# A change to a kernel

A Trainium2 kernel in raw Bass. Each change is traced through the code before it is run; then its result is given, and at the end why.

## The inputs

From the reference program:

~~~python
D_MODEL = 1024
BATCH = 1
SEQ = 1024
DEPTH = 1
DEC_BATCH = 1
DEC_SEQ = 32
PAST_LEN = 128
CHUNK = 64
HEAD_DIM = 64
CONV_DIM = 256
CONV_K = 3
FOX_HEADS = 8
FOX_DIM = FOX_HEADS * HEAD_DIM
MEM_HEADS = 4
MEM_DIM = MEM_HEADS * HEAD_DIM
N_MEM = 256
MIX_DIM = CONV_DIM + FOX_DIM + MEM_DIM
IN_COLS = 3 * CONV_DIM + 3 * FOX_DIM + FOX_HEADS + MEM_DIM
D_FF = 2816
Q_BLOCK = 128
EPS = 1e-6
F32 = jnp.float32
kernel_name = 'hybrid_streaming_conv_fox_memory_step'
_drawn_inputs = setup_inputs
def setup_inputs(seed: int = 0) -> dict:
    key = jax.random.key(seed)
    ks = jax.random.split(key, 32)
    def nrm(k, shape, scale=1.0):
        return jax.random.normal(k, shape, F32) * scale
    def gain(k, n):
        return 1.0 + 0.02 * jax.random.normal(k, (DEPTH, n), F32)
    return {
        'x_prompt': nrm(ks[0], (BATCH, SEQ, D_MODEL)),
        'x_sample': nrm(ks[1], (DEC_BATCH, DEC_SEQ, D_MODEL)),
        'cache_fox_k': nrm(ks[2], (DEPTH, DEC_BATCH, PAST_LEN, FOX_HEADS, HEAD_DIM)),
        'cache_fox_v': nrm(ks[3], (DEPTH, DEC_BATCH, PAST_LEN, FOX_HEADS, HEAD_DIM)),
        'cache_fox_logf': jax.nn.log_sigmoid(2.0 + nrm(ks[4], (DEPTH, DEC_BATCH, PAST_LEN, FOX_HEADS), 0.5)),
        'state_conv': nrm(ks[5], (DEPTH, DEC_BATCH, CONV_K - 1, CONV_DIM)),
        'cache_mem_k': nrm(ks[6], (DEPTH, DEC_BATCH, N_MEM, MEM_HEADS, HEAD_DIM)),
        'cache_mem_v': nrm(ks[7], (DEPTH, DEC_BATCH, N_MEM, MEM_HEADS, HEAD_DIM)),
        'mem_prompt': nrm(ks[8], (BATCH, N_MEM, D_MODEL)),
        'norm_ffn1': gain(ks[9], D_MODEL),
        'w_ffn1_gate': nrm(ks[10], (DEPTH, D_MODEL, D_FF), D_MODEL ** -0.5),
        'w_ffn1_up': nrm(ks[11], (DEPTH, D_MODEL, D_FF), D_MODEL ** -0.5),
        'w_ffn1_down': nrm(ks[12], (DEPTH, D_FF, D_MODEL), D_FF ** -0.5),
        'norm_mix': gain(ks[13], D_MODEL),
        'w_in': nrm(ks[14], (DEPTH, D_MODEL, IN_COLS), D_MODEL ** -0.5),
        'b_forget': 2.0 + nrm(ks[15], (DEPTH, FOX_HEADS), 0.5),
        'conv_w': nrm(ks[16], (DEPTH, CONV_K, CONV_DIM), CONV_K ** -0.5),
        'conv_b': nrm(ks[17], (DEPTH, CONV_DIM), 0.02),
        'q_norm_fox': gain(ks[18], HEAD_DIM),
        'k_norm_fox': gain(ks[19], HEAD_DIM),
        'q_norm_mem': gain(ks[20], HEAD_DIM),
        'k_norm_mem': gain(ks[21], HEAD_DIM),
        'norm_mem': gain(ks[22], D_MODEL),
        'w_mem_kv': nrm(ks[23], (DEPTH, D_MODEL, 2 * MEM_DIM), D_MODEL ** -0.5),
        'w_out': nrm(ks[24], (DEPTH, MIX_DIM, D_MODEL), MIX_DIM ** -0.5),
        'norm_ffn2': gain(ks[25], D_MODEL),
        'w_ffn2_gate': nrm(ks[26], (DEPTH, D_MODEL, D_FF), D_MODEL ** -0.5),
        'w_ffn2_up': nrm(ks[27], (DEPTH, D_MODEL, D_FF), D_MODEL ** -0.5),
        'w_ffn2_down': nrm(ks[28], (DEPTH, D_FF, D_MODEL), D_FF ** -0.5),
        'norm_final': gain(ks[29], D_MODEL),
    }
def setup_inputs(seed=0):
    import zlib
    import numpy as np
    out = dict(_drawn_inputs(seed))
    spreads = {}
    factors = {'cache_fox_logf': 33.176,
     'norm_ffn1': 4.687,
     'conv_b': 34.477,
     'q_norm_fox': 48.733,
     'k_norm_fox': 7.917,
     'q_norm_mem': 8.0,
     'k_norm_mem': 11.071,
     'norm_mem': 2.786,
     'norm_ffn2': 7.963,
     'norm_final': 8.569,
     'state_conv': 3.53}
    for name, (base, spread) in spreads.items():
        noise = np.random.default_rng([zlib.crc32(name.encode()), seed]).standard_normal(out[name].shape)
        drawn = base * np.exp(spread * noise) if base else spread * noise
        out[name] = __import__('jax').numpy.asarray(drawn.astype(out[name].dtype))
    for name, factor in factors.items():
        out[name] = (out[name] * factor).astype(out[name].dtype)
    return out
~~~

## The kernel

This version passes the check below. Parts that the changes do not touch are left out, as marked.

~~~python
import concourse.bass as bass
import concourse.mybir as mybir
from concourse.alu_op_type import AluOpType as ALU
from contextlib import ExitStack, nullcontext
F32 = mybir.dt.float32
F32R = mybir.dt.float32r
BF16 = mybir.dt.bfloat16
ACT = mybir.ActivationFunctionType
AX = mybir.AxisListType
P = 128
EPS = 1e-6
MASKED = -1e30
EXP_LN_SET = "natural_log_exp_and_others"
SILU_SET = "silu_and_others"
def hybrid_step(nc, i, o):
    D = i["x_prompt"].shape[2]
    SEQ = i["x_prompt"].shape[1]
    DEC = i["x_sample"].shape[1]
# ... lines 19 to 23 left out
    FH = i["b_forget"].shape[1]
    FOX = FH * HD
    MEM = i["w_mem_kv"].shape[2] // 2
    T = SEQ + DEC
    KT = D // P
    PAIR = P // HD
    CHUNKS = [(0, 384), (384, 384), (768, T - 768)]
    CN = 384
    TILES = [(t * P, min(P, T - t * P)) for t in range((T + P - 1) // P)]
    NT = len(TILES)
# ... lines 34 to 39 stand in the diff
    Q0 = 3 * CONV
    K0, V0, FG0 = Q0 + FOX, Q0 + 2 * FOX, Q0 + 3 * FOX
    QM0 = FG0 + FH
    SCALE = float(HD) ** -0.5
    ctx = ExitStack()
    with ctx:
        def sb(name, shape, dt=F32, scope=ctx):
            return scope.enter_context(nc.sbuf_tensor(name, shape, dt))
        def sem(name):
            return ctx.enter_context(nc.semaphore(name))
        PS = ctx.enter_context(nc.psum_tensor("banks", [P, 8 * 512], F32))
        def bank(b, n, rows=P):
            return PS[0:rows, 512 * b:512 * b + n]
        raw = sb("w_raw", [P, 4, KT * P])
# ... lines 54 to 59 left out
        whi = sb("w_hi", [P, 4, KT * P], F32R)
        wlo = sb("w_lo", [P, 4, KT * P], F32R)
        ident = sb("ident", [P, P])
        onesD = sb("ones_over_d", [P, P])
# ... lines 64 to 68 left out
        gain = sb("gains", [P, 4, KT])
# ... lines 70 to 80 left out
        HH, HL = (HH0, HH1), (HL0, HL1)
        FT = sb("hforms_f32", [P, 2, 8, QC], F32, g1)
# ... lines 83 to 94 left out
        ca = sb("m1", [P, QC], F32, g1)
# ... lines 96 to 101 left out
        VO = sb("v_and_ones", [P, NT + 1, PAIR, P], F32, ax)
        ktok = sb("k_by_token", [P, NT, P], F32, ax)
        ax.close()
        xT = sb("xT", [P, KT, T])
        g2 = ExitStack()
        xtokb = sb("x_by_token_b", [P, NT - 5, D], F32, g2)
        g2.close()
        g2 = ExitStack()
        sq2 = sb("ffn_squares", [P, 2, KT, QC], F32, g2)
        sb("rest_of_forms1", [P, 14 * 4 * QC - KT * T - 2 * KT * QC], F32, g2)
# ... lines 112 to 120 stand in the diff
        hl = sb("h_lo", [P, KT, T], F32R, ms_)
        mixf = sb("mix_f32", [P, T], F32, ms_)
        sqs = ExitStack()
        sqe = sb("first_squares", [P, 2, KT, QC], F32, sqs)
# ... lines 125 to 129 left out
        nsq = sb("norm_squares", [P, KT, CN], F32, n1s)
        nsum = sb("norm_sum", [P, CN], F32, n1s)
        nr0 = sb("norm_r0", [P, CN], F32, n1s)
        nrm = sb("norm_rstd", [P, CN], F32, n1s)
# ... lines 134 to 162 left out
        PRT = sb("probsT", [P, 4, 512], F32, xs)
# ... lines 164 to 181 left out
        act_rows = nc.dram_tensor("act_rows", (2 * NF, P, T), F32, kind="Internal").ap()
# ... lines 183 to 189 left out
        def semaphores(tag, names):
            return {n: sem(f"{tag}_{n}") for n in names.split()}
        x0 = semaphores("x0", "loaded0 loaded1 loaded2 turned copied_lo copied_hi")
        FFN = semaphores("ffn", "gate_loaded up_loaded gate_sums up_sums gate_hi up_hi gate_lo up_lo gate_sums_lo "
                         "up_sums_lo gate_done up_done gate_m1 up_m1 gate_c up_c silu prod stored forms forms_hi forms_lo "
# ... lines 195 to 201 stand in the diff
        A = semaphores("att", "ck_loaded cv_loaded minusF_loaded proj squares sums rough nrm vcopied cturned past khi kdve "
                       "qhi qlo tturned tcopied scores smax mturned mcopied keyed expd pv rough_sum mixed stored")
        s_init = sem("attention_constants")
        MIX = semaphores("mix", "stored loaded0 loaded1 loaded2 hi lo")
# ... lines 206 to 208 left out
        fin = semaphores("final", "turned dve act gain stored_a stored_b stored_c")
        row_stored = (fin["stored_a"], fin["stored_b"], fin["stored_c"])
# ... lines 211 to 213 left out
        NG = len(ATTEND)
# ... lines 215 to 222 left out
        def split3(eng, out, w_hi, w_lo, x_hi, x_lo, first, last, added=False):
            eng.matmul(out, w_hi, x_hi, start=first, stop=False, skip_group_check=added)
            eng.matmul(out, w_hi, x_lo, start=False, stop=False, skip_group_check=added)
            return eng.matmul(out, w_lo, x_hi, start=False, stop=last, skip_group_check=added)
# ... lines 227 to 229 left out
        PBANK = {"fox": [0, 1, 2, 3, 4, 5, 0, 1, 7], "mem": [0, 1, 2, 3, 4]}
        NORMED = {k: [n for n, u in enumerate(PROJ[k]) if u[0] != "v"] for k in PROJ}
        SUMS_IN = {"fox": {n: n - 1 for n in range(1, 7)}, "mem": {n: n - 1 for n in range(1, 5)}}
# ... lines 233 to 313 left out
        MBANK = 0
# ... lines 315 to 323 left out
        CHAIN = [0, 1, 2, 0, 1, 2, 1]
        XG = [(0, 1, 2), (3, 4), (5, 6, 7, 8)]
        XBANK = [0, 2, 0, 2, 0, 2, 0, 2, 0]
        LEAD = 8
# ... lines 328 to 330 left out
        NU, NS = NF + LEAD, 2 * NF
# ... lines 332 to 345 left out
        FLAT = [(p[0], p[2]) for p in PRODUCTS[0] + PRODUCTS[1]]
# ... lines 347 to 354 left out
        def slots(small, more, first, n):
# ... lines 356 to 365 stand in the diff
        def f_dves(r):
            return sum(3 + len(ts) for ts in FRUNS[:r])
        def f_done(t):
            return f_dves(FRUN[t]) + 3 + t - FRUNS[FRUN[t]][0] + 1
        def f_cols(r, first):
            c = 8 * (r % 2) + first
            return tiny[:, c:c + len(FRUNS[r])]
        def squares_of(n, c):
            return (sqe if n else FT)[:, c] if c < 2 else sq2[:, c - 2]
        def rstd_of(n, s, w):
            return nre[:, s:s + w] if n and s + w <= HALF else nr[:, s:s + w]
        def sums_of(which, u):
# ... lines 378 to 385 stand in the diff
                for t in XG[c]:
                    s, n = TILES[t]
                    src = xp[s:s + n, :] if t < PT else xsm[:, :]
# ... lines 389 to 413 left out
            def second_half(n, kk):
                sp.wait_ge(FFN["spilled1"], 16 * n + 16)
                if kk:
# ... lines 417 to 435 stand in the diff
                    gate_read(NU * n + NU - 1)
                elif p == 2:
                    up_read(NU * n + NU - 1)
                sp.dma_start(raw[:, e % 4, :].rearrange("p (j n) -> p j n", j=2),
                             WD[n][2 * p * P:2 * p * P + 2 * P, 512 * dh:512 * dh + 512].rearrange("(j p) n -> p j n", p=P))\
                  .then_inc(FFN[f"wd_loaded{e % 4}"], 16)
            def ffn_loads(n):
                end = NU * n + NU
                for u in range(NU * n, end):
                    if (u - NU * n) in (2, 4, 6):
# ... lines 446 to 452 left out
                    if u == end - 1:
                        for p in range(4):
                            load_acts(n, 0, p)
# ... lines 456 to 474 stand in the diff
                        sp.dma_start(gain[:, n, :], i[name][0].rearrange("(k p) -> p k", p=P)).then_inc(s_small, 16)
                    for n, name in enumerate(("q_norm_fox", "k_norm_fox", "q_norm_mem", "k_norm_mem")):
# ... lines 477 to 499 left out
            def load_mixer(v):
# ... lines 501 to 503 left out
                if v:
# ... lines 505 to 517 stand in the diff
                sp.dma_start(wfr[:, :, :], cols(w_in, FG0, FH)).then_inc(fg["wloaded"], 16)
# ... lines 519 to 553 left out
            def store_tokens(g):
# ... lines 555 to 559 left out
                dst = o[f"{kind}_k_prompt"][0, 0].rearrange("(t p) h d -> p t (h d)", p=P)
                sp.dma_start(dst[:, :, c:c + P], ktok[:, 0:nt, :]).then_inc(A["stored"], 16)
                if kind == "fox":
                    dst = o["fox_k_sample"][0, 0].rearrange("p h d -> p (h d)")
                    sp.dma_start(dst[:, c:c + P], ktok[0:DEC, PT, :]).then_inc(A["stored"], 16)
                sp.wait_ge(A["tcopied"], upto(NTT, g + 1))
                dst = o[f"{kind}_v_prompt"][0, 0].rearrange("(t p) h d -> p t (h d)", p=P)
                for j in range(PAIR):
                    sp.dma_start(dst[:, :, c + HD * j:c + HD * j + HD], VO[:, 0:nt, j, half_rows(j)])\
                      .then_inc(A["stored"], 16)
                    if kind == "fox":
                        sample = o["fox_v_sample"][0, 0].rearrange("p h d -> p (h d)")
                        sp.dma_start(sample[:, c + HD * j:c + HD * j + HD], VO[0:DEC, PT, j, half_rows(j)])\
                          .then_inc(A["stored"], 16)
# ... lines 574 to 581 stand in the diff
            sp.wait_ge(fg["dve"], 10)
            sp.dma_start(negF_rows, FN[:, :]).then_inc(fg["stored"], 16)
            sp.wait_ge(fg["stored"], 16)
            sp.wait_ge(fg["turned"], 1)
# ... lines 586 to 625 left out
            sp.wait_ge(OUT["lo"], KT)
            load_up(NU)
            sp.wait_ge(OUT["resid"], 24)
            for z in (1, 0):
# ... lines 630 to 642 stand in the diff
            sp.wait_ge(fg["stored"], 48)
        @block.gpsimd
        def _(pool):
            pool.memset(ident[:, :], 0.0).then_inc(s_const, 1)
# ... lines 647 to 659 left out
            pool.affine_select(out=maskb[:, :], in_=maskb[:, :], compare_op=ALU.is_ge, fill=MASKED, base=0,
# ... lines 661 to 669 stand in the diff
            ffn(0)
            def w_lo(v, b):
                pool.wait_ge(W["hi"], 3 * v + b + 1)
                s = w_slot(v, b)
                pool.tensor_tensor(wlo[:, s, :], raw[:, b, :], whi[:, s, :].bitcast(F32), ALU.subtract)\
                    .then_inc(W["lo"], 1)
# ... lines 676 to 686 left out
                    pool.tensor_copy(whi[:, w_slot(v, b), :], raw[:, b, :]).then_inc(W["hi"], 1)
# ... lines 688 to 728 left out
        def _(act):
# ... lines 730 to 736 left out
            def norm_squares(n, c, ready, ks=(0, KT)):
                s, w = CHUNKS[c]
                ready(c)
                if c - 1 in DVE_SUMS[n]:
                    act.wait_ge(NORM[n]["sums"], sums_before(n, c))
                elif c:
                    act.wait_ge(NORM[n]["mean"], c)
                r = slice(*ks)
                a = act.activation(nsq[:, r, 0:w], xT[:, r, s:s + w], ACT.Square)
                if ks[1] == KT:
                    a.then_inc(NORM[n]["squares"], 1)
            def rough(sem_, at, ms, r0):
                act.activation(r0, ms, ACT.Ln, bias=epsc[0:ms.shape[0], 0:1]).then_inc(sem_, 1)
                act.wait_ge(sem_, at + 1)
                act.activation(r0, r0, ACT.Exp, scale=-0.5).then_inc(sem_, 1)
# ... lines 752 to 760 stand in the diff
                act.wait_ge(N["dve"], 11 * c)
                rough(N["rough"], 2 * c, bank(MBANK + c, w), nr0[:, 0:w])
# ... lines 763 to 768 left out
            def norm(n, ready):
                norm_hi(n, 0, range(0, 3))
                norm_squares(n, 1, ready, (0, 4))
                norm_hi(n, 0, range(3, 5))
                norm_squares(n, 1, ready, (4, KT))
                norm_hi(n, 0, range(5, KT))
                norm_squares(n, 2, ready)
                for c in (1, 2):
                    norm_rough(n, c)
                    norm_hi(n, c, range(KT))
# ... lines 779 to 825 left out
            def half_squares(n, c, ready):
                ready(c)
                s = QC * c
                act.activation(squares_of(n, c), xT[:, :, s:s + QC], ACT.Square).then_inc(FNORM["squares"], 1)
            def half_rough(n, c):
# ... lines 831 to 850 stand in the diff
                    if p:
                        act.wait_ge(f["up_done"], 7 * (NS * n + NS) - (0, 3, 1, 0)[p])
# ... lines 853 to 858 stand in the diff
                half_squares(n, 1, ready)
# ... lines 860 to 889 left out
                for w, (which, u, s, z, b0, first, last) in enumerate(PRODUCTS[n]):
# ... lines 891 to 906 left out
                    if w in FORMS_AT:
                        forms_hi(n, 1, FORMS_AT.index(w))
# ... lines 909 to 928 stand in the diff
                x_copy(t)
            def x_ready(c):
                act.wait_ge(x0["copied_lo"], 5 if c < 2 else NT)
                act.wait_ge(x0["copied_hi"], 5 if c < 2 else NT)
            ffn(0, x_ready, lambda: None, lambda: None)
# ... lines 934 to 946 stand in the diff
                    col = s - CHUNKS[c][0] + 512 * cbank(it, 3 * c)
                    act.wait_ge(L["proj"], 9 * it + 3 * c + 1)
                    act.activation(cu[:, s:s + w], PS[:, col:col + w], ACT.Copy).then_inc(L["act"], 1)
# ... lines 950 to 1129 left out
            for b in range(4, KT):
                mix_hi(b)
# ... lines 1132 to 1150 stand in the diff
                s, n = TILES[t]
                dve.wait_ge(x0["turned"], 2 * t + 2)
                dve.tensor_copy(xT[:, 4:8, s:s + n],
                                bank(XBANK[t] + 1, 512).rearrange("p (k n) -> p k n", k=4)[:, :, 0:n])\
                   .then_inc(x0["copied_hi"], 1)
            def rstd(sem_, at, ms, r0, r):
                dve.scalar_tensor_tensor(r, ms, EPS, r0, ALU.add, ALU.mult).then_inc(sem_, 1)
                dve.wait_ge(sem_, at + 1)
                dve.scalar_tensor_tensor(r, r, -0.5, r0, ALU.mult, ALU.mult).then_inc(sem_, 1)
                dve.wait_ge(sem_, at + 2)
                dve.scalar_tensor_tensor(r, r, 1.5, r0, ALU.add, ALU.mult).then_inc(sem_, 1)
                dve.wait_ge(sem_, at + 3)
            def chunk_sums(n, c):
                N, w = NORM[n], CHUNKS[c][1]
                dve.wait_ge(N["squares"], c + 1)
                for st, half in enumerate((4, 2)):
                    if st:
                        dve.wait_ge(N["sums"], 3 * c + st)
                    dve.tensor_tensor(nsq[:, 0:half, 0:w], nsq[:, 0:half, 0:w], nsq[:, half:2 * half, 0:w],
                                      ALU.add).then_inc(N["sums"], 1)
                dve.wait_ge(N["sums"], 3 * c + 2)
                if c:
                    dve.wait_ge(N["mean"], c)
                    dve.wait_ge(N["dve"], 3)
                dve.tensor_tensor(nsum[:, 0:w], nsq[:, 0, 0:w], nsq[:, 1, 0:w], ALU.add).then_inc(N["sums"], 1)
            def norm_rstd(n, c):
                N, w = NORM[n], CHUNKS[c][1]
# ... lines 1178 to 1185 stand in the diff
                if c:
                    norm_rstd(n, c)
                def lo(k):
                    dve.wait_ge(N["hi"], KT * c + k + 1)
# ... lines 1190 to 1280 left out
                dve.tensor_tensor(q[:, 0:4, :], q[:, 0:4, :], q[:, 4:8, :], ALU.add).then_inc(N["sums"], 1)
                dve.wait_ge(N["sums"], at + 1)
                dve.tensor_tensor(q[:, 0:2, :], q[:, 0:2, :], q[:, 2:4, :], ALU.add).then_inc(N["sums"], 1)
                dve.wait_ge(N["sums"], at + 2)
                dve.tensor_tensor(q[:, 4, :], q[:, 0, :], q[:, 1, :], ALU.add).then_inc(N["sums"], 1)
# ... lines 1286 to 1344 left out
            def four_forms(n):
# ... lines 1346 to 1349 left out
                forms(n, 0, 2)
                forms_lo(n, 0, 1)
# ... lines 1352 to 1377 stand in the diff
                if n:
                    half_sums(n, 0)
# ... lines 1380 to 1398 left out
                for w, (which, u, s, z, b0, first, last) in enumerate(PRODUCTS[n]):
# ... lines 1400 to 1434 left out
                    if w in FORMS_AT:
                        forms_sums(n, 1, FORMS_AT.index(w), 0)
# ... lines 1437 to 1454 stand in the diff
            dve.wait_ge(s_small, 16 * (3 + 4 * PAIR + 5))
            dve.tensor_scalar(hgain[:, 4:5], hgain[:, 0:1], SCALE, None, ALU.mult).then_inc(s_smallc, 1)
            dve.tensor_scalar(hgain[:, 5:6], hgain[:, 2:3], SCALE, None, ALU.mult).then_inc(s_smallc, 1)
# ... lines 1458 to 1530 left out
                dve.tensor_tensor(hl[:, b, :], src, hh[:, b, :].bitcast(F32), ALU.subtract).then_inc(MIX["lo"], 1)
# ... lines 1532 to 1635 left out
                mix_lo(b)
# ... lines 1637 to 1656 stand in the diff
            def x_turn(t):
                s, n = TILES[t]
# ... lines 1659 to 1663 left out
                for k in range(KT):
                    b = 512 * (XBANK[t] + k // 4) + P * (k % 4)
                    mm = pe.transpose(PS[:, b:b + n], x_tokens(t, n)[:, k * P:(k + 1) * P], ident[0:n, 0:n])
# ... lines 1667 to 1702 left out
            def pair_product(n, which, u, s, z, b0, by_block):
# ... lines 1704 to 1719 left out
                def part(q, kk):
# ... lines 1721 to 1723 left out
                    mm = split3(pe, bank(b0 + CHAIN[q], QC), w_hi[:, 0, ks], w_lo[:, 0, ks], HH[z][:, q, kk, :],
# ... lines 1725 to 1735 left out
                for q in range(3 if by_block else 0, 7):
# ... lines 1737 to 1784 stand in the diff
            for c in range(2):
# ... lines 1786 to 1791 left out
            def forget_gates():
                pe.wait_ge(fg["wsplit"], 6)
                for c, (s, w) in enumerate(CHUNKS):
                    consumed(ITER["conv"] - 1, c + 1)
                    for k in range(KT):
                        mm = split3(pe, bank(5 + c, w), wfh[:, k, :], wfl[:, k, :], hh[:, k, s:s + w],
# ... lines 1798 to 1808 left out
                    pe.wait_ge(CONVS["dve"], 16 * it + 4 * p + (1 if b == 1 else 4))
# ... lines 1810 to 1816 stand in the diff
                        if it == 0 and b == 1 and c == 0:
# ... lines 1818 to 2074 left out
            for first in (0, 4):
# ... lines 2076 to 2078 left out
                if first == 0:
                    for c in range(2):
# ... lines 2081 to 2096 stand in the diff
    import numpy as np
    import concourse.bacc as bacc
# ... lines 2099 to 2119 left out
~~~

## The check

Each version is built for the chip and then run in the instruction-level simulator with its race detector on. The run must end, and the outputs must be finite and agree with the reference within bounds. A version can fail by a data race, a semaphore race, a deadlock, NaN or inf, wrong values, a read of memory that it has not written, or a refusal by the build. The simulator fills memory that was never written with NaN and refuses most reads of bytes that still belong to an earlier tile.

## Change 1, to the kernel above

~~~diff
--- before.py
+++ after.py
@@ -34,6 +34,7 @@
     PT = SEQ // P
     NF = DFF // (2 * P)
     HALF, QC = T // 2, T // 4
+    DC, DW = 3, T // 3
     NI = 2 * NF
     KEYS = SEQ + PAST + DEC
     U0, C0, B0 = 0, CONV, 2 * CONV
@@ -112,9 +113,14 @@
         g3 = ExitStack()
         xtoka = sb("x_by_token_a", [P, 5, D], F32, g3)
         g3.close()
-        aca = sb("acts_a", [P, 7, 2, 2, HALF], F32R, g2)
-        astg = sb("acts_f32", [P, 4, 2, HALF], F32, g2)
-        acb = sb("acts_b", [P, 4, 2, 2, HALF], F32R, g2)
+        aca = sb("acts_a", [P, 10, 2, 2, DW], F32R, g2)
+        sb("rest_of_forms0", [P, 14 * 4 * QC - 40 * DW], F32, g2)
+        astg = sb("acts_f32", [P, 4, 2, DW], F32, g2)
+        sb("rest_of_forms_f32", [P, 16 * QC - 8 * DW], F32, g2)
+        acb = sb("acts_b", [P, 1, 2, 2, DW], F32R, g2)
+        sb("rest_of_norm", [P, T + 2 * HALF - 4 * DW], F32, g2)
+        yst = sb("y_by_token", [P, 3, D], F32, g2)
+        gfin = sb("final_gain", [P, D], F32, g2)
         g2.close()
         ms_ = ExitStack()
         hh = sb("h_hi", [P, KT, T], F32R, ms_)
@@ -195,7 +201,7 @@
                          "spilled0 spilled1 again back act_loaded0 act_loaded1 act_loaded2 act_loaded3 act_hi act_lo "
                          "wd_loaded0 wd_loaded1 wd_loaded2 wd_loaded3 wd_hi wd_lo down_done down_out resid")
         FNORM = semaphores("ffn_norm", "squares sums mean rough dve")
-        NORM = {1: semaphores("norm", "squares sums mean taken rough dve hi lo")}
+        NORM = {1: semaphores("norm", "squares sums mean rough dve hi lo")}
         fg = semaphores("forget", "wloaded wsplit proj dve act past turned copied stored")
         W = semaphores("w_mixer", "loaded hi lo")
         CONVS = semaphores("conv", "proj stored state_loaded act dve")
@@ -356,10 +362,16 @@
             if first >= 8:
                 return more[:, first - 8:first - 8 + n, :]
             return small[:, :, :].rearrange("p a (h n) -> p (a h) n", n=4 * P)[:, first:first + n, :]
-        GROUPS = [(z, dh) for z in range(2) for dh in range(2)]
-        DBANK = [6, 7, 0, 1, 2, 3, 4, 5]
-        FRUNS = [(0,), (1, 2), (3, 4), (5, 6), (7, 8)]
-        FBANK = [6, 0, 2, 4]
+        GROUPS = [(c, dh) for c in range(DC) for dh in range(2)]
+        NE = len(GROUPS) * NF
+        DBANK = [[6, 7, 0, 1], [2, 4, 5, 3]]
+        LASTG = len(GROUPS) - 1
+        FRUNS = [(0, 1), (2, 3), (4,), (5,), (6,), (7, 8)]
+        FEARLY = 3
+        FBANK = [6, 0, 6, 0, 6, 0, 2, 4, 6]
+        FBEFORE = {t: max([u for u in range(t) if FBANK[u] == FBANK[t]], default=None) for t in range(NT)}
+        FINAL_AT = [(LASTG, 5), (LASTG, 9), (LASTG, 10)]
+        FINAL_TURN = {1: (0, 1), 5: (2, 3), 8: (4,)}
         FRUN = {t: r for r, ts in enumerate(FRUNS) for t in ts}
         def f_acts(r):
             return sum(len(ts) + 2 for ts in FRUNS[:r])
@@ -378,8 +390,8 @@
             return SSE if which == "gate" and u == NU else SS
         def x_tokens(t, n):
             return xtoka[0:n, t, :] if t < 5 else xtokb[0:n, t - 5, :]
-        def acts(z_p):
-            return aca[:, z_p] if z_p < 7 else acb[:, z_p - 7]
+        def acts(p):
+            return aca[:, p] if p < 10 else acb[:, p - 10]
         @block.sync
         def _(sp):
             def load_x(c):
@@ -417,19 +429,19 @@
                     sp.wait_ge(FFN["forms"], 6 * (8 * n + 4 + kk - 1) + 2)
                 sp.dma_start(xst[:, :, :], x_spill.rearrange("p (a k) n -> p a k n", a=2)[:, :, kk, HALF:T])\
                   .then_inc(FFN["again"], 16)
-            def load_acts(n, z, p):
-                m = 2 * NF * n + NF * z + p
-                sp.wait_ge(FFN["stored"], 16 * (NS * n + NS - (0 if z else LEAD)))
-                if z or p >= 4:
+            def load_acts(n, c, p):
+                m = DC * NF * n + NF * c + p
+                sp.wait_ge(FFN["stored"], 16 * (NS * n + NS - (0 if c else LEAD)))
+                if c or p >= 4:
                     sp.wait_ge(FFN["act_lo"], m - 3)
                 elif p == 0:
                     sp.wait_ge(FFN["forms_lo"], 8 * n + 8)
                 sp.dma_start(astg[:, m % 4, :, :],
-                             act_rows[2 * p:2 * p + 2, :, HALF * z:HALF * z + HALF].rearrange("j p n -> p j n"))\
+                             act_rows[2 * p:2 * p + 2, :, DW * c:DW * c + DW].rearrange("j p n -> p j n"))\
                   .then_inc(FFN[f"act_loaded{m % 4}"], 16)
             def load_down(n, g, p):
-                z, dh = GROUPS[g]
-                e = 4 * NF * n + NF * g + p
+                dh = GROUPS[g][1]
+                e = NE * n + NF * g + p
                 if NF * g + p >= 4:
                     sp.wait_ge(FFN["wd_lo"], e - 3)
                 elif p == 0:
@@ -456,19 +468,31 @@
                             load_down(n, 0, p)
                     for s in range(STEP0[u], LAST[u] + 1):
                         store_act(s)
-                for g in range(4):
+                for g in range(len(GROUPS)):
                     for p in range(NF):
                         if g == 0 and p < 4:
                             continue
                         load_down(n, g, p)
                         if g == 0:
                             load_acts(n, 0, p)
-                        elif 3 <= NF * g + p - NF < NF + 3:
-                            load_acts(n, 1, NF * g + p - NF - 3)
+                        else:
+                            c, q = divmod(NF * g + p - NF - 3, 2 * NF)
+                            if 0 <= q < NF and c + 1 < DC:
+                                load_acts(n, c + 1, q)
                         if g == 0 and p == 4:
                             sp.wait_ge(FFN["up_done"], 7 * (NS * n + NS))
                             sp.wait_ge(FFN["spilled0"], 16 * n + 16)
                             sp.dma_start(xT[:, :, :], x_spill).then_inc(FFN["back"], 16)
+                        if n and (g, p) == (1, 0):
+                            sp.dma_start(gfin[:, :], i["norm_final"].broadcast_to((P, D))).then_inc(fin["gain"], 16)
+                        if n and (g, p) == (LASTG, NF - 2):
+                            for t in range(2):
+                                store_y(t)
+            def store_y(t):
+                s, n = TILES[t]
+                sp.wait_ge(fin["dve"], f_done(t))
+                dst = o["y_prompt"][0][s:s + n, :] if t < PT else o["y_sample"][0]
+                sp.dma_start(dst, yst[0:n, t % 3, :]).then_inc(row_stored[t % 3], 16)
             def small_columns():
                 with nc.allow_non_contiguous_dma(reason="small columns"):
                     for n, name in enumerate(("norm_mix", "norm_ffn2", "norm_mem"), 1):
@@ -505,13 +529,13 @@
                     sp.wait_ge(W["lo"], 3 * v)
                 for b, (w, c) in enumerate(src):
                     if v == 0:
-                        sp.wait_ge(FFN["wd_lo"], 4 * NF - 3 + b)
+                        sp.wait_ge(FFN["wd_lo"], NE - 3 + b)
                     sp.dma_start(raw[:, b, :].rearrange("p (k n) -> p k n", k=KT), cols(w, it * P + c))\
                       .then_inc(W["loaded"], 16)
             def store_mix(b):
                 sp.dma_start(mix_rows[b], mixf[:, :]).then_inc(MIX["stored"], 16)
             load_mixer(0)
-            sp.wait_ge(FFN["resid"], 32)
+            sp.wait_ge(FFN["resid"], KT * DC)
             sp.dma_start(x_spill, xT[:, :, :]).then_inc(s_xkeep, 16)
             sp.wait_ge(NORM[1]["lo"], 3 * KT)
             with nc.allow_non_contiguous_dma(reason="8 columns"):
@@ -574,8 +598,8 @@
             def load_w_out(b):
                 sp.dma_start(raw[:, b % 4, :], w_out[b * P:(b + 1) * P, :]).then_inc(OUT[f"loaded{b % 4}"], 16)
             mem_rows = i["mem_prompt"][0].rearrange("(t p) d -> p t d", p=P)
-            sp.wait_ge(FFN["wd_lo"], 4 * NF)
-            sp.wait_ge(FFN["down_done"], 4 * NF)
+            sp.wait_ge(FFN["wd_lo"], NE)
+            sp.wait_ge(FFN["down_done"], NE)
             sp.wait_ge(fg["proj"], 3)
             sp.wait_ge(s_xkeep, 16)
             load_cached(0)
@@ -630,13 +654,8 @@
                 spill(z)
             second_half(1, 0)
             ffn_loads(1)
-            sp.wait_ge(FFN["wd_lo"], 8 * NF)
-            sp.dma_start(raw[:, 3, :], i["norm_final"].broadcast_to((P, D))).then_inc(fin["gain"], 16)
-            for t in range(NT):
-                s, n = TILES[t]
-                sp.wait_ge(fin["dve"], f_done(t))
-                dst = o["y_prompt"][0][s:s + n, :] if t < PT else o["y_sample"][0]
-                sp.dma_start(dst, raw[0:n, t % 3, :]).then_inc(row_stored[t % 3], 16)
+            for t in range(2, NT):
+                store_y(t)
             for n, done in enumerate(row_stored):
                 sp.wait_ge(done, 16 * len(range(n, NT, 3)))
             sp.wait_ge(CONVS["stored"], 32 * ITER["conv"])
@@ -661,9 +680,9 @@
                                pattern=[[-1, P]], channel_multiplier=1).then_inc(s_const, 1)
             def ffn(n):
                 f = FFN
-                for g, (z, dh) in enumerate(GROUPS):
+                for g in range(len(GROUPS)):
                     for p in range(NF):
-                        e = 4 * NF * n + NF * g + p
+                        e = NE * n + NF * g + p
                         pool.wait_ge(f["wd_hi"], e + 1)
                         pool.tensor_tensor(wlo[:, e % 4, :], raw[:, e % 4, :], whi[:, e % 4, :].bitcast(F32), ALU.subtract)\
                             .then_inc(f["wd_lo"], 1)
@@ -752,9 +771,7 @@
             def first_rough(n):
                 N, w = NORM[n], CHUNKS[0][1]
                 act.wait_ge(N["mean"], 1)
-                act.activation(nsum[:, 0:w], bank(DBANK[0], w), ACT.Copy).then_inc(N["taken"], 1)
-                act.wait_ge(N["taken"], 1)
-                rough(N["rough"], 0, nsum[:, 0:w], nr0[:, 0:w])
+                rough(N["rough"], 0, bank(MBANK, w), nr0[:, 0:w])
             def norm_rough(n, c):
                 N, w = NORM[n], CHUNKS[c][1]
                 act.wait_ge(N["mean"], c + 1)
@@ -831,20 +848,18 @@
                 N = FNORM
                 act.wait_ge(N["mean"], 4 * n + c + 1)
                 rough(N["rough"], 8 * n + 2 * c, bank(4 + c, QC), squares_of(n, c)[:, 5, :])
-            def act_hi(n, z, p):
+            def act_hi(n, c, p):
                 f = FFN
-                m = 2 * NF * n + NF * z + p
+                m = DC * NF * n + NF * c + p
                 act.wait_ge(f[f"act_loaded{m % 4}"], 16 * (m // 4) + 16)
-                if z:
-                    act.wait_ge(f["down_done"], 4 * NF * n + NF + p + 1)
+                if c:
+                    act.wait_ge(f["down_done"], NE * n + NF * (2 * c - 1) + p + 1)
                 elif p == 0:
                     act.wait_ge(f["up_done"], 7 * (NS * n + NS - LEAD))
-                elif p == 7:
-                    act.wait_ge(f["stored"], 16 * (NS * n + NS))
                 act.activation(acts(p)[:, 0, :, :], astg[:, m % 4, :, :], ACT.Copy).then_inc(f["act_hi"], 1)
             def wd_hi(n, g, p):
                 f = FFN
-                e = 4 * NF * n + NF * g + p
+                e = NE * n + NF * g + p
                 act.wait_ge(f[f"wd_loaded{e % 4}"], 16 * (e // 4) + 16)
                 if NF * g + p < 4:
                     act.wait_ge(f["gate_done"], 7 * (NS * n + NS))
@@ -853,6 +868,21 @@
                 else:
                     act.wait_ge(f["down_done"], e - 3)
                 act.activation(whi[:, e % 4, :], raw[:, e % 4, :], ACT.Copy).then_inc(f["wd_hi"], 1)
+            def final_squares(r):
+                tiles = FRUNS[r]
+                for x, t in enumerate(tiles):
+                    n = TILES[t][1]
+                    act.wait_ge(fin["turned"], 2 * t + 2)
+                    if r > 1 and x == 0:
+                        act.wait_ge(fin["dve"], f_dves(r - 1))
+                    if r or x:
+                        act.wait_ge(fin["act"], f_acts(r) + x)
+                    else:
+                        act.wait_ge(FFN["act_lo"], 2 * DC * NF)
+                    act.activation(astg[0:n].rearrange("p a j n -> p (a j n)")[:, 0:D], bank(FBANK[t], D, n), ACT.Square,
+                                   scale=float(D) ** -0.5, accum_out=f_cols(r, 0)[0:n, x:x + 1]).then_inc(fin["act"], 1)
+                act.wait_ge(fin["act"], f_acts(r) + len(tiles))
+                rough(fin["act"], f_acts(r) + len(tiles), f_cols(r, 0), f_cols(r, 2))
             def ffn(n, ready, weights_free, more_free):
                 f, u0 = FFN, NU * n
                 half_squares(n, 0, ready)
@@ -909,20 +939,22 @@
                     if w == len(PRODUCTS[n]) - 1:
                         wd_hi(n, 0, 0)
                         act_hi(n, 0, 0)
-                if n == 0:
-                    nc.scalar.preload_act_table_set(EXP_LN_SET)
-                for k in range(1, 4 * NF):
+                nc.scalar.preload_act_table_set(EXP_LN_SET)
+                for k in range(1, NE):
                     g, p = divmod(k, NF)
-                    if n == 0 and (g, p) == (2, 6):
-                        act.wait_ge(f["act_lo"], 2 * NF)
-                        norm_squares(1, 0, lambda c: act.wait_ge(f["resid"], 16))
-                    if n == 0 and (g, p) == (3, 3):
+                    if n == 0 and (g, p) == (LASTG - 1, 6):
+                        act.wait_ge(f["act_lo"], DC * NF)
+                        norm_squares(1, 0, lambda c: act.wait_ge(f["resid"], 2 * KT))
+                    if n == 0 and (g, p) == (LASTG, 4):
                         first_rough(1)
                     wd_hi(n, g, p)
                     if g == 0:
                         act_hi(n, 0, p)
-                    if NF <= k - 4 < 2 * NF:
-                        act_hi(n, 1, k - 4 - NF)
+                    c, q = divmod(k - 4 - NF, 2 * NF)
+                    if 0 <= c < DC - 1 and q < NF:
+                        act_hi(n, c + 1, q)
+                    if n and (g, p) in FINAL_AT:
+                        final_squares(FINAL_AT.index((g, p)))
             nc.scalar.preload_act_table_set(EXP_LN_SET)
             act.wait_ge(s_const, 12)
             for t in XG[0] + XG[1]:
@@ -934,13 +966,13 @@
             def conv_hi(it, b):
                 act.wait_ge(W["loaded"], 48 * it + 48)
                 if it == 0:
-                    act.wait_ge(FFN["down_done"], 4 * NF - 3 + b)
+                    act.wait_ge(FFN["down_done"], NE - 3 + b)
                 elif b:
                     act.wait_ge(CONVS["proj"], 9 * it - 3 + b)
                 act.activation(whi[:, w_slot(it, b), :], raw[:, b, :], ACT.Copy).then_inc(W["hi"], 1)
             for b in range(3):
                 conv_hi(0, b)
-            norm(1, lambda c: act.wait_ge(FFN["resid"], 32 if c else 16))
+            norm(1, lambda c: act.wait_ge(FFN["resid"], KT * DC))
             def conv_step(it):
                 L = CONVS
                 for p, (s, w, sh, c) in enumerate(CPIECES):
@@ -1132,19 +1164,8 @@
                 w_out_hi(b)
             ffn(1, lambda c: act.wait_ge(OUT["resid"], 2 * KT if c < 2 else 3 * KT),
                 lambda: act.wait_ge(OUT["done"], 2 * KT + 5), lambda: None)
-            nc.scalar.preload_act_table_set(EXP_LN_SET)
-            for r, tiles in enumerate(FRUNS):
-                for x, t in enumerate(tiles):
-                    n = TILES[t][1]
-                    act.wait_ge(fin["turned"], 2 * t + 2)
-                    if r > 1 and x == 0:
-                        act.wait_ge(fin["dve"], f_dves(r - 1))
-                    if r or x:
-                        act.wait_ge(fin["act"], f_acts(r) + x)
-                    act.activation(astg[0:n].rearrange("p a j n -> p (a j n)")[:, 0:D], bank(FBANK[t % 4], D, n), ACT.Square,
-                                   scale=float(D) ** -0.5, accum_out=f_cols(r, 0)[0:n, x:x + 1]).then_inc(fin["act"], 1)
-                act.wait_ge(fin["act"], f_acts(r) + len(tiles))
-                rough(fin["act"], f_acts(r) + len(tiles), f_cols(r, 0), f_cols(r, 2))
+            for r in range(FEARLY, len(FRUNS)):
+                final_squares(r)
         @block.vector
         def _(dve):
             def x_copy(t):
@@ -1178,8 +1199,7 @@
                 dve.wait_ge(N["rough"], 2 * c + 2)
                 if c:
                     dve.wait_ge(N["dve"], 11 * c)
-                ms = bank(MBANK + c, w) if c else nsum[:, 0:w]
-                rstd(N["dve"], 11 * c, ms, nr0[:, 0:w], nrm[:, 0:w])
+                rstd(N["dve"], 11 * c, bank(MBANK + c, w), nr0[:, 0:w], nrm[:, 0:w])
             def norm_chunk(n, c):
                 N = NORM[n]
                 s, w = CHUNKS[c]
@@ -1352,26 +1372,39 @@
                 forms(n, 0, 3)
                 forms_lo(n, 0, 2)
                 forms_lo(n, 0, 3)
-            def act_lo(n, z, p):
+            def act_lo(n, c, p):
                 f = FFN
-                m = 2 * NF * n + NF * z + p
+                m = DC * NF * n + NF * c + p
                 dve.wait_ge(f["act_hi"], m + 1)
                 dve.tensor_tensor(acts(p)[:, 1, :, :], astg[:, m % 4, :, :], acts(p)[:, 0, :, :].bitcast(F32),
                                   ALU.subtract).then_inc(f["act_lo"], 1)
             def add_down(n, g):
                 f = FFN
-                z, dh = GROUPS[g]
+                c, dh = GROUPS[g]
+                s = DW * c
                 if g == 0:
                     dve.wait_ge(f["back"], 16 * n + 16)
-                for e in range(8):
-                    d, c = 4 * dh + e // 2, e % 2
-                    s = HALF * z + QC * c
-                    if e < 7:
-                        dve.wait_ge(f["down_out"], 28 * n + 7 * g + e + 1)
+                for x in range(4):
+                    d = 4 * dh + x
+                    if x < 3:
+                        dve.wait_ge(f["down_out"], 3 * len(GROUPS) * n + 3 * g + x + 1)
                     else:
-                        dve.wait_ge(f["down_done"], 4 * NF * n + NF * g + NF)
-                    dve.scalar_tensor_tensor(xT[:, d, s:s + QC], bank(DBANK[e], QC), 0.5, xT[:, d, s:s + QC],
+                        dve.wait_ge(f["down_done"], NE * n + NF * g + NF)
+                    dve.scalar_tensor_tensor(xT[:, d, s:s + DW], bank(DBANK[g % 2][x], DW), 0.5, xT[:, d, s:s + DW],
                                              ALU.mult, ALU.add).then_inc(f["resid"], 1)
+            def final_rows(r):
+                tiles = FRUNS[r]
+                at, k = f_dves(r), len(tiles)
+                dve.wait_ge(fin["act"], f_acts(r) + k + 2)
+                if r:
+                    dve.wait_ge(fin["dve"], at)
+                rstd(fin["dve"], at, f_cols(r, 0), f_cols(r, 2), f_cols(r, 4))
+                for x, t in enumerate(tiles):
+                    n = TILES[t][1]
+                    if t >= 3:
+                        dve.wait_ge(row_stored[t % 3], 16 * (t // 3))
+                    dve.scalar_tensor_tensor(yst[0:n, t % 3, :], bank(FBANK[t], D, n), f_cols(r, 4)[0:n, x:x + 1],
+                                             gfin[0:n, :], ALU.mult, ALU.mult).then_inc(fin["dve"], 1)
             def ffn(n, ready):
                 f, u0 = FFN, NU * n
                 ready()
@@ -1437,18 +1470,23 @@
                         forms_sums(n, 1, FORMS_AT.index(w), 1)
                 for p in range(1, NF):
                     act_lo(n, 0, p)
-                add_down(n, 0)
-                for p in range(NF - 4):
-                    act_lo(n, 1, p)
-                add_down(n, 1)
-                for p in range(NF - 4, NF):
-                    act_lo(n, 1, p)
-                if n == 0:
-                    chunk_sums(1, 0)
-                add_down(n, 2)
+                for c in range(DC):
+                    add_down(n, 2 * c)
+                    if c + 1 < DC:
+                        for p in range(NF - 4):
+                            act_lo(n, c + 1, p)
+                        add_down(n, 2 * c + 1)
+                        for p in range(NF - 4, NF):
+                            act_lo(n, c + 1, p)
+                        if n == 0 and c == DC - 2:
+                            chunk_sums(1, 0)
                 if n == 0:
                     norm_rstd(1, 0)
-                add_down(n, 3)
+                else:
+                    dve.wait_ge(fin["gain"], 16)
+                    for r in range(FEARLY):
+                        final_rows(r)
+                add_down(n, LASTG)
             for t in XG[0] + XG[1]:
                 x_copy(t)
             ffn(0, lambda: dve.wait_ge(s_gain, 16))
@@ -1637,20 +1675,8 @@
             dve.wait_ge(s_xback, 16)
             out_resid(0, 2 * KT)
             ffn(1, lambda: None)
-            dve.wait_ge(fin["gain"], 16)
-            for r, tiles in enumerate(FRUNS):
-                at = f_dves(r)
-                k = len(tiles)
-                dve.wait_ge(fin["act"], f_acts(r) + k + 2)
-                if r:
-                    dve.wait_ge(fin["dve"], at)
-                rstd(fin["dve"], at, f_cols(r, 0), f_cols(r, 2), f_cols(r, 4))
-                for x, t in enumerate(tiles):
-                    n = TILES[t][1]
-                    if t >= 3:
-                        dve.wait_ge(row_stored[t % 3], 16 * (t // 3))
-                    dve.scalar_tensor_tensor(raw[0:n, t % 3, :], bank(FBANK[t % 4], D, n), f_cols(r, 4)[0:n, x:x + 1],
-                                             raw[0:n, 3, :], ALU.mult, ALU.mult).then_inc(fin["dve"], 1)
+            for r in range(FEARLY, len(FRUNS)):
+                final_rows(r)
         @block.tensor
         def _(pe):
             pe.wait_ge(s_const, 12)
@@ -1737,48 +1763,63 @@
                     ready(q)
                     for kk in range(4):
                         part(q, kk)
+            def final_turn(t):
+                s, n = TILES[t]
+                before = FBEFORE[t]
+                for k in range(KT):
+                    if k == 0 and before is not None:
+                        pe.wait_ge(fin["dve"], f_done(before))
+                    if k == 0 and t < 5:
+                        pe.wait_ge(FFN["resid"], 2 * KT * DC - 4)
+                    elif k == 0 and FBANK[t] in DBANK[1]:
+                        pe.wait_ge(FFN["resid"], 2 * KT * DC)
+                    if k == 4 and t >= 5:
+                        pe.wait_ge(FFN["resid"], 2 * KT * DC)
+                    b = 512 * (FBANK[t] + k // 4) + P * (k % 4)
+                    mm = pe.transpose(PS[0:n, b:b + P], xT[:, k, s:s + n], ident[:, :])
+                    if k % 4 == 3:
+                        mm.then_inc(fin["turned"], 1)
             def down_group(n, g):
                 f = FFN
-                z, dh = GROUPS[g]
-                mean_first = n == 0 and g == 3
-                if mean_first:
-                    w = CHUNKS[0][1]
-                    pe.wait_ge(NORM[1]["sums"], 3)
-                    pe.wait_ge(f["resid"], 17)
-                    pe.matmul(bank(DBANK[0], w), onesD[:, :], nsum[:, 0:w], start=True, stop=True)\
-                      .then_inc(NORM[1]["mean"], 1)
+                c, dh = GROUPS[g]
                 for p in range(NF):
-                    e = 4 * NF * n + NF * g + p
+                    e = NE * n + NF * g + p
+                    if n == 0 and (g, p) == (LASTG, 2):
+                        w = CHUNKS[0][1]
+                        pe.wait_ge(NORM[1]["sums"], 3)
+                        pe.wait_ge(f["resid"], KT * DC - 4)
+                        pe.matmul(bank(MBANK, w), onesD[:, :], nsum[:, 0:w], start=True, stop=True)\
+                          .then_inc(NORM[1]["mean"], 1)
                     pe.wait_ge(f["wd_lo"], e + 1)
                     if dh == 0:
-                        pe.wait_ge(f["act_lo"], 2 * NF * n + NF * z + p + 1)
+                        pe.wait_ge(f["act_lo"], DC * NF * n + NF * c + p + 1)
                     a = acts(p)
                     for j in range(2):
                         first, last = p == 0 and j == 0, p == NF - 1 and j == 1
-                        for x in (1, 2, 3, 4, 5, 6, 7, 0) if first and mean_first else range(8):
-                            d, c = x // 2, x % 2
-                            if first and g:
-                                pe.wait_ge(f["resid"], 32 * n + 8 * g - 7 + x)
-                                if mean_first and x == 0:
-                                    pe.wait_ge(NORM[1]["taken"], 1)
-                            elif first and x == 0:
+                        for x in range(4):
+                            if first and g > 1:
+                                pe.wait_ge(f["resid"], KT * DC * n + 4 * (g - 2) + x + 1)
+                            elif first and g == 0 and x == 0:
                                 pe.wait_ge(FNORM["dve"], 12 * n + 12)
+                            elif first and (g, x) in ((0, 2), (1, 0)):
                                 pe.wait_ge(f["silu"], 4 * (NS * n + NS))
                                 pe.wait_ge(f["gate_c"], 5 * (NS * n + NS))
-                            elif first and x == 5:
+                            elif first and g == 1:
                                 pe.wait_ge(f["prod"], 4 * (NS * n + NS) - 3)
-                            elif first and x in (6, 7):
-                                pe.wait_ge(f["up_c"], 5 * (NS * n + NS) - (0, 1)[x - 6])
-                            ws = slice(512 * j + d * P, 512 * j + d * P + P)
-                            mm = split3(pe, bank(DBANK[x], QC), whi[:, e % 4, ws], wlo[:, e % 4, ws],
-                                        a[:, 0, j, QC * c:QC * c + QC], a[:, 1, j, QC * c:QC * c + QC], first, last)
-                            if last and x < 7:
+                                pe.wait_ge(f["up_c"], 5 * (NS * n + NS))
+                            ws = slice(512 * j + x * P, 512 * j + x * P + P)
+                            mm = split3(pe, bank(DBANK[g % 2][x], DW), whi[:, e % 4, ws], wlo[:, e % 4, ws],
+                                        a[:, 0, j, :], a[:, 1, j, :], first, last)
+                            if last and x < 3:
                                 mm.then_inc(f["down_out"], 1)
                     mm.then_inc(f["down_done"], 1)
+                    if n and g == LASTG:
+                        for t in FINAL_TURN.get(p, ()):
+                            final_turn(t)
             def ffn(n):
                 for w, (which, u, s, z, b0, first, last) in enumerate(PRODUCTS[n]):
                     pair_product(n, which, u, s, z, b0, w == 0)
-                for g in range(4):
+                for g in range(len(GROUPS)):
                     down_group(n, g)
             for t in XG[0] + XG[1]:
                 x_turn(t)
@@ -1810,7 +1851,7 @@
             for it in range(ITER["conv"]):
                 for c, (s, w) in enumerate(CHUNKS):
                     if it == 0 and c == 0:
-                        pe.wait_ge(FFN["resid"], 32)
+                        pe.wait_ge(FFN["resid"], KT * DC)
                     if it == 0 and c == 1:
                         norm_mean(1, 2)
                     for b in range(3):
@@ -2081,16 +2122,8 @@
                         half_mean_of_sum(1, c)
             pe.wait_ge(OUT["resid"], 3 * KT)
             ffn(1)
-            for t in range(NT):
-                s, n = TILES[t]
-                pe.wait_ge(FFN["resid"], 58 + 2 * t if t < 4 else 64)
-                if t >= 4:
-                    pe.wait_ge(fin["dve"], f_done(t - 4))
-                for k in range(KT):
-                    b = 512 * (FBANK[t % 4] + k // 4) + P * (k % 4)
-                    mm = pe.transpose(PS[0:n, b:b + P], xT[:, k, s:s + n], ident[:, :])
-                    if k % 4 == 3:
-                        mm.then_inc(fin["turned"], 1)
+            for t in range(5, NT):
+                final_turn(t)
 _OUTS = ["y_prompt", "y_sample", "fox_k_prompt", "fox_v_prompt", "fox_logf_prompt", "conv_state_prompt",
          "mem_k_prompt", "mem_v_prompt", "fox_k_sample", "fox_v_sample", "fox_logf_sample", "conv_state_sample"]
 def kernel(**inputs):
~~~

### Trace

**Step 1. Hunks in order.**
- Constants `DC=3` and `DW=T//3`.
- Buffers: `aca` has 10 slots, `acb` 1, `astg` is narrower. Fillers are added, plus `yst` and `gfin`.
- The semaphore `taken` is dropped.
- `GROUPS` has 6 entries, `NE=66`. `DBANK` becomes two sets. `FRUNS`, `FBANK`, `FBEFORE`, `FINAL_AT` and `FINAL_TURN` are new or changed.
- SP: `load_acts`, `load_down`, the group loop, `gfin` load, `store_y`, mixer waits, tail.
- Pool: the group loop.
- ACT: `first_rough`, `act_hi`, `wd_hi`, `final_squares`, loop positions, `resid` counts.
- DVE: `norm_rstd`, `act_lo`, `add_down`, `final_rows`, loop order.
- PE: `final_turn`, `down_group`, tail.

**Step 2. Sizes.** T=1056, HALF=528, QC=264, DW=352, NF=11, NT=9, KT=8. `aca` takes 10·4·352=14080 floats and its filler 704, giving 14784=14·4·QC. `astg` takes 2816 and its filler 1408, giving 4224. `acb` takes 1408 and its filler 704, giving 2112. `yst` and `gfin` take 4096. The sum is 25216 floats against 27456 before, so space shrinks.

**Step 3. Does the norm scratch still miss live activations?** `nsq`, `nsum`, `nr0` and `nrm` take 3072+3·384=4224 floats, exactly the old `astg`. The old schedule wrote `nsq` while `aca` and `acb` were live, and the new fillers keep both boundaries of that region. The base lies in left-out lines. `act.wait_ge(f["act_lo"], DC * NF)` (33) empties `astg` before `norm_squares` at (4,6).

**Step 4. Is the removed `stored` wait at p==7 needed?** Old `acb` ran 8448 floats, past the norm region into staging. New `acb` holds only p=10 in the first 1408 floats of the 2112 that it shares with `rest_of_norm`. Its load chain starts with `forms_lo` 8n+8 at p==0, after the norm values' last use. By the names and sizes, it is not needed.

**Step 5. Activation chunks.** Chunk 0 reads columns 0:352, inside the first half, so `stored` minus LEAD suffices. Chunks 1 and 2 wait for all stores. SP loads chunk c+1, slot q at k=14+22c+q; ACT converts it at k=15+22c+q. First: k=15, q=0, waiting `down_done` NF·1+1=12. Last for chunk 2: k=47, q=10, waiting 33+11=44. Those name group 2c-1, the last reader of the slot. For k=11 the `divmod` gives c=-1, q=19, which is skipped. `load_acts` waits for `act_lo` m-3, the previous user of the same slot modulo 4.

**Step 6. PSUM in the down product.** Group 0 uses 6, 7, 0, 1; group 1 uses 2, 4, 5, 3. Banks 0 and 1 get `silu` and `gate_c` at x=2, bank 2 at (1,0), and banks 4, 5, 3 get `prod` and `up_c`. In the old order banks 3, 4, 5 needed those same counters. Group 2, x=0 waits `resid` 1, the first add of group 0; group 5, x=3 waits 4·3+4=16, the last of group 3. `down_out` is 18n+3g+x+1, three increments per group, matching `if last and x < 3`. A 352-column output fits one bank.

**Step 7. Early norm, n=0.** `norm_squares` of columns 0:384 waits `resid` 16, groups 0 to 3, hence columns 0:704 are final. DVE runs `chunk_sums` after add 3 and `act_lo` 32. ACT issued all `act_hi` by k=47, before k=50, so no cycle. PE writes the mean into bank 0 at (5,2) after `resid` 20, which is group 4's evacuation; group 5 works in 2 to 5. ACT and then DVE read bank 0, ordered by `rough`. Later conv products depend on `hi`/`lo`, derived from that rstd. `taken` has no printed user left.

**Step 8. Do the final pieces inside group 5 deadlock?** PE transposes tiles 0,1 after p=1, waiting `resid` 44. ACT at (5,5) has passed `wd_hi`, needing p≤1, then finds `turned`=4. DVE row 0 makes `fin dve` 4, row 1 makes 5. PE after p=5 transposes tile 2 waiting `f_done(0)`=4 and tile 3 waiting 5. ACT (5,9) squares run 1. After p=8 tile 4 waits `f_done(2)`=5+3+1=9. DVE row 3 needs `row_stored[0]` 16, and SP issues `store_y(0)` after `load_down(5,9)`, which needs only `wd_lo` through p=5. `load_down(5,10)` follows once `fin dve` reaches 5. DVE reaches `add_down(LASTG)` afterwards; PE's group 5 needs nothing from it. No cycle closes.

**Step 9. Final data and banks.** Tiles 0 to 4 end at column 640, below 704. Tile 5 reads 640:768: k<4 needs 44, already observed by PE, and k=4 waits 48. Tiles 6 and 7 enter banks 2/3 and 4/5 after 48. Tile 8 uses bank 6 after `f_done(4)`=14. Squares overwrite `astg` after `act_lo` 66. `rough` for run 5 reads column 9 on all partitions though tile 8 writes 32; run 1 (same parity, two tiles) wrote that column, so it is not NaN. `f_dves` is 0, 5, 10, 14, 18, 22. `store_y` for t≥2 waits `f_done(t)` in order, and slot reuse waits `16 * (t // 3)`.

**Step 10. Is `gfin` free at (1,0), n=1?** The DMA writes floats 3072 to 4096 past the norm region. SP has waited `up_done` in full. Whether the `store_act` issues behind it also waited for their products is in left-out lines. Completion of the last stores is awaited only from (1,3), in `load_acts`. The Trainium skill's DMA page says two DMAs of one queue are not ordered, so a store still reading bytes under `gfin` would be a race. Whether staging reaches past 3072 floats after the norm region is set by left-out lines. The printed lines show only `ca`, 264 floats, so no overlap is established. `yst` is written in group 5, after `stored` was awaited by SP for chunk 1 and carried through `act_loaded` and `act_hi` to DVE.

**Step 11. Operands.** The final row reads one PSUM tensor, an SBUF scalar and SBUF `gfin`, all from partition 0, as the Trainium skill's PSUM page allows. `fin["gain"]` is waited for before `final_rows`.

**Step 12. Weighing.** Counters, banks and slots agree, and no cycle was found. The riskiest new access is the `gfin` load; the full `stored` wait comes slightly later, and the layout that decides it is not printed. For the early transposes, `pe.wait_ge(FFN["resid"], 2 * KT * DC - 4)` closes the hazard. The forecast is a pass, with a data race as the main alternative.

Verdict before the run: it passes the check (chance of passing: 74 in 100).

### Result

The version failed with a data race.

~~~text
RaceCondition: Single-core race (core 0)
WRITE(w_raw) without proper synchronization with prior op WRITE(w_raw) that updates ffn_wd_loaded0 to 272, but this WRITE only waited on ffn_wd_loaded0 >= 256. Both are SDMA packets (numbered per (queue, engine) ring, over the whole run, in the order their producers registered them): prior is packets on HWDGE queue of SP (qSPDynamicHW) engines 0,1,2,3,4,5,6,7,8,9,10,11,12,13,14,15 (#228 on engine 0); current is packets on HWDGE queue of SP (qSPDynamicHW) engines 0,1,2,3,4,5,6,7,8,9,10,11,12,13,14,15 (#230 on engine 0): same ring (engine 0), but no packet from #228 up to (not including) #230 ca [cut]
Prior Instruction I-513 :  SP DMACopy wait:S[ffn_wd_lo]>=61 out=[dt.float32@w_raw_set:[[4096, 128], [512, 2], [1, 512]]] in=[dt.float32@in_w_ffn1_down_set+2359808:[[1024, 128], [131072, 2], [1, 512]]] queue=qSPDynamicHW mode=Copy oob_is_err=True cce_op=AluOpType.bypass single_packet=False ant_dge_precooked=True  update:S[ffn_wd_loaded0]+=16
Current Instruction I-517 :  SP DMACopy wait:S[ffn_wd_lo]>=63 out=[dt.float32@w_raw_set:[[4096, 128], [128, 8], [1, 128]]] in=[dt.float32@in_w_in_set:[[2568, 128], [328704, 8], [1, 128]]] queue=qSPDynamicHW mode=Copy oob_is_err=True cce_op=AluOpType.bypass single_packet=False ant_dge_precooked=True  update:S[w_mixer_loaded]+=16
~~~

## Trying a fix

The message pairs two writes of `w_raw` slot 0. The prior one, I-513, is the down-weight load e=64: it waits `wd_lo` 61 and brings `wd_loaded0` to 272, its 17th use. The current one, I-517, is `load_mixer(0)` with b=0, waiting `wd_lo` 63; the message is cut at its ring clause. `NE - 3 + b` was right for 44 loads, since 44 is a multiple of 4. With NE=66 the last slot 0 load is e=64, needing 65, and slot 1 needs 66. `conv_hi` has the same slip in `down_done`. In pass n=1, `e % 4` also starts at slot 2, while `gate_read` at p=0, `up_read` at p=2 and the first `up_done` waits likely assume slots 0 to 3. Waiting for NE, and restarting the slots with `e % NE % 4` and per-slot totals, supplies both without reordering work.

~~~diff
--- before.py
+++ after.py
@@ -449,7 +449,7 @@
                 elif p == 2:
                     up_read(NU * n + NU - 1)
-                sp.dma_start(raw[:, e % 4, :].rearrange("p (j n) -> p j n", j=2),
+                sp.dma_start(raw[:, e % NE % 4, :].rearrange("p (j n) -> p j n", j=2),
                              WD[n][2 * p * P:2 * p * P + 2 * P, 512 * dh:512 * dh + 512].rearrange("(j p) n -> p j n", p=P))\
-                  .then_inc(FFN[f"wd_loaded{e % 4}"], 16)
+                  .then_inc(FFN[f"wd_loaded{e % NE % 4}"], 16)
             def ffn_loads(n):
                 end = NU * n + NU
@@ -530,5 +530,5 @@
                 for b, (w, c) in enumerate(src):
                     if v == 0:
-                        sp.wait_ge(FFN["wd_lo"], NE - 3 + b)
+                        sp.wait_ge(FFN["wd_lo"], NE)
                     sp.dma_start(raw[:, b, :].rearrange("p (k n) -> p k n", k=KT), cols(w, it * P + c))\
                       .then_inc(W["loaded"], 16)
@@ -685,5 +685,6 @@
                         e = NE * n + NF * g + p
                         pool.wait_ge(f["wd_hi"], e + 1)
-                        pool.tensor_tensor(wlo[:, e % 4, :], raw[:, e % 4, :], whi[:, e % 4, :].bitcast(F32), ALU.subtract)\
+                        b = e % NE % 4
+                        pool.tensor_tensor(wlo[:, b, :], raw[:, b, :], whi[:, b, :].bitcast(F32), ALU.subtract)\
                             .then_inc(f["wd_lo"], 1)
             ffn(0)
@@ -861,5 +862,6 @@
                 f = FFN
                 e = NE * n + NF * g + p
-                act.wait_ge(f[f"wd_loaded{e % 4}"], 16 * (e // 4) + 16)
+                b = e % NE % 4
+                act.wait_ge(f[f"wd_loaded{b}"], 16 * (n * len(range(b, NE, 4)) + e % NE // 4 + 1))
                 if NF * g + p < 4:
                     act.wait_ge(f["gate_done"], 7 * (NS * n + NS))
@@ -868,5 +870,5 @@
                 else:
                     act.wait_ge(f["down_done"], e - 3)
-                act.activation(whi[:, e % 4, :], raw[:, e % 4, :], ACT.Copy).then_inc(f["wd_hi"], 1)
+                act.activation(whi[:, b, :], raw[:, b, :], ACT.Copy).then_inc(f["wd_hi"], 1)
             def final_squares(r):
                 tiles = FRUNS[r]
@@ -967,5 +969,5 @@
                 act.wait_ge(W["loaded"], 48 * it + 48)
                 if it == 0:
-                    act.wait_ge(FFN["down_done"], NE - 3 + b)
+                    act.wait_ge(FFN["down_done"], NE)
                 elif b:
                     act.wait_ge(CONVS["proj"], 9 * it - 3 + b)
@@ -1809,5 +1811,6 @@
                                 pe.wait_ge(f["up_c"], 5 * (NS * n + NS))
                             ws = slice(512 * j + x * P, 512 * j + x * P + P)
-                            mm = split3(pe, bank(DBANK[g % 2][x], DW), whi[:, e % 4, ws], wlo[:, e % 4, ws],
+                            b = e % NE % 4
+                            mm = split3(pe, bank(DBANK[g % 2][x], DW), whi[:, b, ws], wlo[:, b, ws],
                                         a[:, 0, j, :], a[:, 1, j, :], first, last)
                             if last and x < 3:
~~~

With `wd_lo` and `down_done` at 66 every down-weight slot is free before the mixer fills it, and all 66 loads are issued by then, so neither wait can block. Pass 1 uses slots 0 to 3 as before the change; its counts start from 17, 17, 16, 16 uses. Within a pass the `e - 3` waits still name the previous user. The remaining risk is a second fault in the early final work or at `gfin`, which this race may have hidden. Chance of passing: 75 in 100.

The patched version passed the check.

The patched version passed, so the mixer race is gone; it was not run on a chip. The patch cures the fault. It orders slightly more than the slots need: b=0 now waits for 66 where 65 suffices, while b=2 follows b=1 anyway. That `conv_hi` slips too rests on `w_slot`, which is left out, as the slot restart rests on left-out lines. No run tested either alone.

## Why change 1 failed

A wait of the form total minus 3 plus slot index names a slot's last use only when the total is a multiple of 4. The numbering `e % 4` in `load_down` sets that rule, and `4 * NF` = 44 met it, which is what protected `load_mixer(0)` before the change.

A chip could compute wrong values too: the Trainium skill's DMA page says that a DMA may start before an earlier one on the same queue has finished writing, so the two writes of slot 0 are not ordered. Besides, nothing made the mixer load wait for ACT or Pool to read e=64.

The trace in hindsight. No step visited the changed line `sp.wait_ge(FFN["wd_lo"], NE - 3 + b)`. Step 1 listed "mixer waits" and nothing followed them up. Step 5 tested slot modulo 4 only for activations, and step 12's "Counters, banks and slots agree" claimed more than had been checked.

It was assumed that replacing `4 * NF` by `NE` kept the meaning. Step 2 had NF=11 and step 1 had `NE=66`; dividing 66 by 4 leaves 2. Setting `raw[:, b, :]` in `load_mixer` beside `raw[:, e % 4, :]` in `load_down` would have shown the gap.

The suspicion in step 10 about `gfin` was left open. Its reason was also too broad: within one queue of one DMA engine a later packet's write comes after an earlier packet's read, so only packets on different engines could race there. The patched version keeps that load unchanged, and its run shows no race on it.

To carry over. When a change alters the trip count of a rotating buffer, recompute which trip last uses each slot, and check every wait written as total minus constant plus slot index in the code that takes the buffer over. With slots numbered from 0 and a constant one less than the number of slots, such waits cover every slot only if the count is a multiple of the number of slots; here slots 0 and 1 were exposed and slot 2 was not.
